# A change to a kernel

A Trainium2 kernel in raw Bass. Each change is traced through the code before it is run; then its result is given, and at the end why.

## The inputs

From the reference program:

~~~python
D_MODEL = 1024
BATCH = 1
SEQ = 256
DEPTH = 2
GRID_W = 64
CTX_LEN = 256
N_MIXERS = 2
N_POOL_LAYERS = (DEPTH + 1) // 2
N_DELTA_LAYERS = DEPTH // 2
NORM_EPS = 1e-6
POOL_WINDOWS = (2, 4, 8, 16)
N_POOL_GROUPS = 4
POOL_GROUP = D_MODEL // N_POOL_GROUPS
DN_HEADS = 8
DN_HEAD_DIM = D_MODEL // DN_HEADS
DN_CONV = 5
DN_CHUNK = 64
PEER_HEADS = 8
PEER_KEY_DIM = 256
PEER_N_KEYS = 128
PEER_N_EXPERTS = PEER_N_KEYS ** 2
PEER_TOPK = 16
PEER_BLOCK = 128
kernel_name = "hybrid_pool_deltanet_peer_dit"
_drawn_inputs = setup_inputs
def setup_inputs(seed: int = 0) -> dict:
    key = jax.random.key(seed)
    ks = jax.random.split(key, 24)
    D = D_MODEL
    f32 = jnp.float32
    nrm = lambda k, shape, s: jax.random.normal(k, shape, f32) * s
    dt = jnp.exp(jax.random.uniform(ks[13], (N_DELTA_LAYERS, 2, DN_HEADS), f32,
                                    minval=float(np.log(1e-3)), maxval=float(np.log(1e-1))))
    return {
        "x": nrm(ks[0], (BATCH, SEQ, D), 1.0),
        "c": nrm(ks[1], (BATCH, D), 1.0),
        "ctx": nrm(ks[2], (BATCH, CTX_LEN, D), 1.0),
        "c_ctx": nrm(ks[3], (D,), 1.0),
        "mod_w": nrm(ks[4], (DEPTH, D, 6 * D), 0.5 * D ** -0.5),
        "mod_b": nrm(ks[5], (DEPTH, 6 * D), 0.02),
        "norm1_g": 1.0 + nrm(ks[6], (DEPTH, D), 0.02),
        "norm2_g": 1.0 + nrm(ks[7], (DEPTH, D), 0.02),
        "pool_w": nrm(ks[8], (N_POOL_LAYERS, N_POOL_GROUPS, POOL_GROUP, POOL_GROUP), POOL_GROUP ** -0.5),
        "pool_scale": 1.0 + nrm(ks[9], (N_POOL_LAYERS, D), 0.1),
        "dn_w_in": nrm(ks[10], (N_DELTA_LAYERS, D, 4 * D + 4 * DN_HEADS), D ** -0.5),
        "dn_conv_w": nrm(ks[11], (N_DELTA_LAYERS, DN_CONV, 3 * D), DN_CONV ** -0.5),
        "dn_a_log": jnp.log(jax.random.uniform(ks[12], (N_DELTA_LAYERS, 2, DN_HEADS), f32, minval=1.0, maxval=16.0)),
        "dn_dt_bias": dt + jnp.log(-jnp.expm1(-dt)),
        "dn_norm_g": 1.0 + nrm(ks[14], (N_DELTA_LAYERS, DN_HEAD_DIM), 0.02),
        "dn_w_out": nrm(ks[15], (N_DELTA_LAYERS, D, D), D ** -0.5),
        "peer_wq": nrm(ks[16], (DEPTH, D, PEER_HEADS * PEER_KEY_DIM), D ** -0.5),
        "peer_keys": nrm(ks[17], (DEPTH, PEER_HEADS, 2, PEER_N_KEYS, PEER_KEY_DIM // 2), (PEER_KEY_DIM // 2) ** -0.5),
        "peer_u": nrm(ks[18], (DEPTH, PEER_N_EXPERTS, D), D ** -0.5),
        "peer_v": nrm(ks[19], (DEPTH, PEER_N_EXPERTS, D), 0.5),
        "final_g": 1.0 + nrm(ks[20], (D,), 0.02),
    }
def setup_inputs(seed=0):
    import zlib
    import numpy as np
    out = dict(_drawn_inputs(seed))
    spreads = {}
    factors = {'ctx': 3.055,
     'c_ctx': 4.378,
     'norm1_g': 4.146,
     'norm2_g': 3.287,
     'dn_norm_g': 8.0,
     'final_g': 2.952}
    for name, (base, spread) in spreads.items():
        noise = np.random.default_rng([zlib.crc32(name.encode()), seed]).standard_normal(out[name].shape)
        drawn = base * np.exp(spread * noise) if base else spread * noise
        out[name] = __import__('jax').numpy.asarray(drawn.astype(out[name].dtype))
    for name, factor in factors.items():
        out[name] = (out[name] * factor).astype(out[name].dtype)
    return out
~~~

## The kernel

This version passes the check below. Parts that the changes do not touch are left out, as marked.

~~~python
from contextlib import ExitStack
import numpy as np
import concourse.bass as bass
import concourse.mybir as mybir
F32 = mybir.dt.float32
F32R = mybir.dt.float32r
BF16 = mybir.dt.bfloat16
U32 = mybir.dt.uint32
I32 = mybir.dt.int32
ACT = mybir.ActivationFunctionType
ALU = mybir.AluOpType
AX = mybir.AxisListType
P = 128
D = 1024
NC = D // P
T = 256
# ... lines 17 to 21 left out
HEADS = 8
# ... lines 23 to 42 left out
AHEAD = 2
# ... lines 44 to 55 left out
def build(nc, a, out):
    ctx = ExitStack()
    with ctx:
        def sb(name, shape, dt=F32):
            return ctx.enter_context(nc.sbuf_tensor(name, shape, dt))
        def sem(name):
            return ctx.enter_context(nc.semaphore(name))
# ... lines 63 to 136 left out
        CH = P // 2
        NV = 2 * HEADS
# ... lines 139 to 141 left out
        BE = at(21504, NV, CH)
        EE = at(22528, NV, 2, CH)
        X = at(24576, NV, CH)
        UM = at(25600, 2, HEADS, P)
        WT = at(27648, 2, 2, HEADS, CH)
        KG = at(29696, 2, HEADS, P)
        DA = at(31744, NV, CH)
        DC = X
        AE = {2: [g4[d].rearrange("p (a b) -> p a b", a=HEADS) for d in range(2)],
              3: [DA[:, HEADS * d:HEADS * d + HEADS, :] for d in range(2)]}
        QG = {2: at(12288, 2, 2, HEADS, CH), 3: at(6144, 2, 2, HEADS, CH)}
        bt = at(20480, 2, HEADS)
        ident_b = at(20640, CH).bitcast(BF16)
        amask_b = at(20704, 2 * P).bitcast(BF16)[:, 0:4 * CH].rearrange("p (a b) -> p a b", a=4)
# ... lines 156 to 164 left out
        o_stats = EE.rearrange("p v a i -> p (v a i)")[:, 0:5 * 2 * HEADS].rearrange("p (k s h) -> p k s h", k=5, s=2)
# ... lines 166 to 168 left out
        C_EYE, C_STRICT, C_INCL, C_E0, C_LEV = 0, 1, 3, 5, 7
        def full_mask(i):
            return masks[:, P * i:P * (i + 1)]
        def chunk_mask(i, n=1):
            o = 5 * P + CH * i
            return masks[:, o:o + CH * n].rearrange("p (a b) -> p a b", a=n)
        BODIES = [(b // 2, (b % 2, 1 - b % 2)) for b in range(4)]
        GROUPS = [(0, 0), (1, 0), (0, 1), (1, 1)]
        def slot_of(b, st):
            return (b + st) % 2
        def slot_tokens(s, i):
            t0 = P * s if i == 0 else P * (1 - s) + CH
            return slice(t0, t0 + CH)
        def half(st, d):
            cc = st if d == 0 else 1 - st
            return cc, slice(CH * cc, CH * cc + CH)
        keys = region(80, (NQ, NKEYS))
        rt = region(108, (1024,))
        top_idx = region(105, (16, 3 * TOPK))
        top = [region(104, (16, TOPK))] + [top_idx[:, :, q * TOPK:(q + 1) * TOPK] for q in (2, 0, 1)]
        qT = region(96, (NQ, T))
        ytok = region(8, (NT, D))
        sq_c = region(16, (NC, T))
        hn_c = region(24, (NC, T))
        nrm_c = region(32, (NC, T))
        inv_c = region(40, (T,))
        std_c = region(41, (T,))
        h_ctx = region(24, (NC, T))
        sc = region(112, (2 * HEADS, 2, NKEYS))
        pY = ctx.enter_context(nc.psum_tensor("pY", [P, 4, 512], F32))
        pS_pair = ctx.enter_context(nc.psum_tensor("pS", [P, 2, 512], F32))
        pG_pair = ctx.enter_context(nc.psum_tensor("pG", [P, 2, 512], F32))
        pS = [pS_pair[:, i] for i in range(2)]
        pG = [pG_pair[:, i] for i in range(2)]
# ... lines 203 to 208 stand in the diff
        hi_ready = sem("hi_ready")
        lo_ready = sem("lo_ready")
        block_done = sem("block_done")
        evacuated = sem("evacuated")
        consts_in = sem("consts_in")
        cvec_in = sem("cvec_in")
        ident_in = sem("ident_in")
        c_hi = sem("c_hi")
        c_lo = sem("c_lo")
        mod_hi = sem("mod_hi")
        mod_lo = sem("mod_lo")
        tokens_in = [sem("ctx_tokens_in"), sem("x_tokens_in")]
        pool_w_in = sem("pool_w_in")
        window_in = [sem("ctx_window_in"), sem("x_window_in")]
        c_spilled = sem("c_spilled")
        chunks_ready = sem("chunks_ready")
        x_chunks = sem("x_chunks")
        x_hat = sem("x_hat")
        z_mm = sem("z_mm")
        z_sb = sem("z_sb")
        ready = sem("ready")
        silu_done = sem("silu_done")
        mod_in = [sem(f"mod_in{i}") for i in range(MOD_RING)]
        mod_done = sem("mod_done")
        row_ready = sem("row_ready")
        mods_T = sem("mods_T")
        mod_ready = sem("mod_ready")
        c_major_ready = sem("c_major_ready")
        c_row_out = sem("c_row_out")
        c_rows_in = sem("c_rows_in")
        mod_tile_in = sem("mod_tile_in")
# ... lines 240 to 300 left out
        def span_at(n):
            i = n if n < N_SPAN else n - N_SPAN
            return i // BITS, 2 * (i % QUAD) + i % BITS // QUAD
        def mod_slot(j):
            if j < RING:
                return raw[j][:, :, :].rearrange("p c e -> p (c e)").rearrange("p (c e) -> p c e", c=2)
            return region(44 + 4 * j, (2, GRP))
        U_PICKS = NE - RING - N_SPAN - N_HALF
        U_ROUTE = RING * 2 * HEADS
        NEG = -3.0e38
        consts2_in = sem("consts2_in")
        c_in = sem("c_in")
        ab_mm = sem("ab_mm")
        tap_first = sem("tap_first")
        silu_c = sem("silu_c")
        l2_sq = sem("l2_sq")
        l2_mm = sem("l2_mm")
        gl_x = sem("gl_x")
        gl_e = sem("gl_e")
        gl_done = sem("gl_done")
        logs_in = sem("logs_in")
        beta_in = sem("beta_in")
        tabs_built = sem("tabs_built")
        small_mm = sem("small_mm")
        trans_mm = sem("trans_mm")
        kt_sb = sem("kt_sb")
        vt_sb = sem("vt_sb")
        kk_mm = sem("kk_mm")
        tabs = sem("tabs")
        ex_ready = sem("ex_ready")
        diag = sem("diag")
        arg_mm = sem("arg_mm")
# ... lines 333 to 339 stand in the diff
        arg2_mm = sem("arg2_mm")
        ae1 = sem("ae1")
        ae2 = sem("ae2")
        att = sem("att")
        qb_mm = sem("qb_mm")
        er = sem("er")
        qg = sem("qg")
        kg = sem("kg")
        rp = sem("rp")
        x_ready = sem("x_ready")
        e_mm = sem("e_mm")
        e_sb = sem("e_sb")
        ew = sem("ew")
        w_mm = sem("w_mm")
        wt_sb = sem("wt_sb")
        u_mm = sem("u_mm")
        u_sb = sem("u_sb")
        ws_mm = sem("ws_mm")
        vn = sem("vn")
        ds_mm = sem("ds_mm")
        s_upd = sem("s_upd")
        o_done = sem("o_done")
        q_sq_in = sem("q_sq_in")
        o_sq = sem("o_sq")
        q_mm = sem("q_mm")
        o_added = sem("o_added")
        o_var_in = sem("o_var_in")
        o_std = sem("o_std")
        o_scaled = sem("o_scaled")
        o_T = sem("o_T")
        o_norm = sem("o_norm")
        y_res = sem("y_res")
        block = ctx.enter_context(nc.Block())
        KD = 2 * L0
        NKV = 2 * HEADS
# ... lines 375 to 380 stand in the diff
            def loop(self, i, per):
                self.base, self.i, self.per, self.start = self.n, i, per, self.n
            def end(self, trips):
                assert self.n - self.base == self.per, (self.n - self.base, self.per)
                self.n, self.base = self.base + self.per * trips, None
            def link(self, ins):
                self.mark(ins)
                self.wait()
            def mark(self, ins):
                self.n += 1
                ins.then_inc(self.s, 1)
            def wait(self):
                self.eng.wait_ge(self.s, self.n if self.base is None else self.i * self.per + self.n)
        @block.sync
        def _(sp):
            sp.dma_start(c_vec, a["cT"]).then_inc(cvec_in, 16)
            def adaln_weights(n0, n1):
                for c in range(MOD_RING * n0, MOD_RING * n1):
                    if n0:
                        sp.wait_ge(mod_lo, c - MOD_RING + 1)
                    sp.dma_start(mod_slot(c % MOD_RING), a["mod_wT"][c]).then_inc(mod_in[c % MOD_RING], 16)
            sp.dma_start(ident[:, :], a["ident"]).then_inc(ident_in, 16)
            adaln_weights(0, 1)
            for dst, src in ((small[:, 0:DEPTH * NMOD], a["mod_bT"]),
                             (small[:, 96:96 + 2 * DEPTH * NC], a["gainT"]),
                             (pool_scale, a["pool_scaleT"])):
                sp.dma_start(dst, src).then_inc(consts_in, 16)
            sp.dma_start(res[1], a["ctxT"]).then_inc(tokens_in[0], 16)
            adaln_weights(1, 2)
            sp.dma_start(pool_w, a["pool_wT"]).then_inc(pool_w_in, 16)
            sp.dma_start(window[:, 8:16, :], a["window"][:, 8:16, :]).then_inc(window_in[0], 16)
# ... lines 412 to 452 left out
            stream(KD, W_IN + HEADS, NKV)
            stream(KD + NKV, W_IN, NIN)
            stream(KD + NKV + NIN, W_OUT, NC)
# ... lines 456 to 461 left out
        def _(act):
# ... lines 463 to 475 left out
            def norm_root(k):
# ... lines 477 to 479 left out
                s.activation(norm_std[k] if k < 4 else std_c if k == 4 else std, pG[1 if k < 3 else 0][:, 0:T], ACT.Sqrt,
                             bias=eps[:, :]).then_inc(std_ready, 1)
            def split_hi(n, k0, j):
# ... lines 483 to 487 left out
                s.copy(hi[slot][:, :, :], raw[slot][:, :, :]).then_inc(hi_ready, 1)
            def h_high(src, q):
                s.copy(h_hi[:, 4 * q:4 * q + 4, :], src[:, 4 * q:4 * q + 4, :]).then_inc(h_hi_ready, 1)
            def peer(g, k0, e0, last, after=None):
                preload(ACT.Gelu)
                def q_blocks(b0, nb):
                    with act.Fori(0, nb // RING) as n:
                        for j in range(RING):
                            split_hi(n, k0 + b0, j + AHEAD)
                            act.wait_ge(block_done, RING * n + (k0 + b0 + j + 1 + RING))
                            s.copy(qT[:, bass.ds(RING * n + (b0 + j), 1), :], pS[j % 2][:, 0:T].unsqueeze(1)).then_inc(evacuated, 1)
# ... lines 499 to 510 left out
                def u_blocks(b0, nb):
                    with act.Fori(0, nb // RING) as n:
                        for j in range(RING):
                            split_hi(n, k0 + NQ + b0, j + AHEAD)
                            act.wait_ge(block_done, RING * n + (k0 + NQ + b0 + j + 1 + RING))
                            s.activation(buf[:, bass.ds(RING * n + (b0 + j), 1), :], pS[j % 2][:, 0:T].unsqueeze(1), ACT.Gelu).then_inc(evacuated, 1)
                act.wait_ge(spilled, (32, 48, 64)[g])
                u_blocks(0, U_ROUTE)
                for j in range(RING):
# ... lines 520 to 525 left out
                    s.activation(buf[:, U_ROUTE + j, :], pY[:, j, 0:T], ACT.Gelu).then_inc(evacuated, 1)
# ... lines 527 to 536 left out
                def u_gelu(b):
                    act.wait_ge(block_done, k0 + NQ + b + 1 + RING)
                    s.activation(buf[:, b, :], pS[b % 2][:, 0:T], ACT.Gelu).then_inc(evacuated, 1)
# ... lines 540 to 557 left out
                def v_body(n, b0, peel):
                    for j in range(RING):
                        b = RING * n + (b0 + j) if n is not None else b0 + j
                        act.wait_ge(block_done, b + (kv + 1))
                        s.copy(w_h(j), buf[:, bass.ds(b, 1), :] if n is not None else buf[:, b:b + 1, :]).then_inc(w_hi, 1)
# ... lines 563 to 573 left out
                s.copy(ytok[:, 0, :], pY[:, 0:2, :].rearrange("p a b -> p (a b)")).then_inc(y_tok, 1)
# ... lines 575 to 581 left out
            def mod_parts(*groups):
                for c in (RING * m + j for m in groups for j in range(RING)):
# ... lines 584 to 586 left out
                    s.copy(hi[c % RING][:, :, :].rearrange("p c e -> p (c e)"), mod_slot(c % MOD_RING).rearrange("p c e -> p (c e)")).then_inc(mod_hi, 1)
            def mod_rows(*groups):
                for m in groups:
                    act.wait_ge(mod_done, m * RING + RING + MOD_RING)
                    s.copy(row[m % 2], pS[m % 2][0:4, :]).then_inc(row_ready, 1)
            def to_sbuf(k, *groups):
                for w in groups:
                    act.wait_ge(z_mm, 4 * k + w + 1)
                    s.copy(z_tok[1 - k][:, w].rearrange("p r c -> p (r c)"), pY[:, w, :]).then_inc(z_sb, 1)
            act.wait_ge(silu_done, 1)
            cs = small[:, 128:128 + 2 * NC].rearrange("p (c b) -> p c b", b=2)
            s.copy(c_parts[:, :, 0:2], cs).then_inc(c_hi, 1)
# ... lines 599 to 632 left out
            for f in range(2):
                to_sbuf(1, 2 * f, 2 * f + 1)
                act.wait_ge(chunks_ready, 4 + 2 * f + 2)
                s.copy(h_hi[:, 4 * f:4 * f + 4, :], nrm[:, 4 * f:4 * f + 4, :]).then_inc(h_hi_ready, 1)
# ... lines 637 to 639 left out
            def conv_blocks(k0, e0, w0, dst, nb, after=(None, None)):
# ... lines 641 to 647 left out
                def gate(n, i):
                    act.wait_ge(evacuated, RING * n + (2 + e0 + RING * i + RING))
# ... lines 650 to 661 left out
            KZ, EZ = KD + NKV + 3 * HEADS, E2 + NKV + 3 * HEADS
            def early_z(j):
                act.wait_ge(block_done, KZ + j + 1 + RING)
                s.copy(zs[:, j:j + 1, :], pS[j % 2][:, 0:T].unsqueeze(1)).then_inc(evacuated, 1)
            act.wait_ge(consts2_in, 16 * 7)
            conv_blocks(KD, E2, HEADS, conv_c, NKV,
                        (lambda: norm(5, res[0], lambda: act.wait_ge(fin_ready, 2)), lambda: norm_root(5)))
            act.wait_ge(silu_c, NKV // RING)
# ... lines 670 to 679 left out
            conv_blocks(KD + NKV, E2 + NKV, 0, conv_x, 3 * HEADS, (decay_logs, lambda: None))
            s.activation(k_sq[1], conv_x[:, HEADS:2 * HEADS], ACT.Square).then_inc(l2_sq, 1)
            for j in range(AHEAD):
                split_hi(None, KZ, j + AHEAD)
                early_z(j)
            act.wait_ge(l2_mm, 1)
            act.wait_ge(gl_done, 1)
            s.activation(logs, pG[1][:, P:P + 32].rearrange("p (a h) -> p a h", a=4), ACT.Ln, bias=eps[:, :], scale=float(D)).then_inc(logs_in, 1)
            preload(ACT.Exp)
            act.wait_ge(tabs_built, 1)
            s.activation(beta, lb_b, ACT.Exp).then_inc(beta_in, 1)
            def prepare(b, ph):
                if b % 2 == 0:
                    if b:
                        act.wait_ge(kg, b)
                    for t in range(2):
                        for f in range(2):
                            act.wait_ge(trans_mm, 2 * (b + t) + f + 1)
                            s.copy(KT[:, t, 4 * f:4 * f + 4], pY[:, f, :].rearrange("p (h i) -> p h i", i=P)).then_inc(kt_sb, 1)
                act.wait_ge(tabs, b + 1)
                s.activation(ex[:, b % 2], tab[:, b % 2], ACT.Exp).then_inc(ex_ready, 1)
                act.wait_ge(be1, b + 1)
                for d in range(2):
                    x = BE[:, HEADS * d:HEADS * d + HEADS, :]
                    s.activation(x, x, ACT.Exp).then_inc(be2, 1)
                if ph:
                    act.wait_ge(ae1, b - 1)
                    for d in range(2):
                        s.activation(AE[b][d], AE[b][d], ACT.Exp).then_inc(ae2, 1)
                    act.wait_ge(qb_mm, 2 * (b - 2) + 1)
                    s.activation(QG[b][:, 0], pY[:, 0:2, :].rearrange("p c (h i) -> p c h i", i=CH), ACT.Exp).then_inc(er, 1)
# ... lines 711 to 719 stand in the diff
            def levels(b):
                for lv in range(4):
# ... lines 722 to 728 stand in the diff
                    act.wait_ge(w_mm, 2 * b + q + 1)
                    for cc in range(2):
                        i = s.copy(WT[:, cc, :, 4 * q:4 * q + 4, :], pY[:, 2 * q + cc, :].rearrange("p (d h i) -> p d h i", d=2, h=4))
                    i.then_inc(wt_sb, 1)
            for b, (ph, tiles) in enumerate(BODIES):
                prepare(b, ph)
                levels(b)
            act.wait_ge(u_mm, 8)
            s.activation(q_sq, conv_x[:, 0:HEADS], ACT.Square).then_inc(q_sq_in, 1)
            preload(ACT.Silu)
            s.activation(zs[:, 0:RING], zs[:, 0:RING], ACT.Silu)
            kz = NKV + 3 * HEADS + RING
            def o_square(st, q):
                act.wait_ge(o_added, 2 * st + q + 1)
                s_ = slot_of(3, st)
                s.activation(o_sqs[:, s_, 4 * q:4 * q + 4], o_tok[:, s_, 4 * q:4 * q + 4], ACT.Square).then_inc(o_sq, 1)
            def o_roots(st, q):
                act.wait_ge(o_var_in, 2 * st + q + 1)
                s_ = slot_of(3, st)
                s.activation(o_root[:, s_, 4 * q:4 * q + 4], o_var[:, s_, 4 * q:4 * q + 4], ACT.Sqrt, bias=eps_q[:, :], scale=float(NC)).then_inc(o_std, 1)
            for j in range(RING):
                split_hi(None, KD + kz, j + AHEAD)
                act.wait_ge(block_done, KD + kz + j + 1 + RING)
                s.activation(zs[:, RING + j:RING + j + 1, :], pY[:, 3, 0:T].unsqueeze(1), ACT.Silu).then_inc(evacuated, 1)
                if j == 1:
                    act.wait_ge(kg, 4)
                    o_square(0, 0)
                    o_square(0, 1)
            preload(ACT.Sqrt)
            o_roots(0, 0)
            o_roots(0, 1)
# ... lines 760 to 762 left out
            for f in range(2):
                act.wait_ge(o_norm, f + 1)
                s.copy(h_hi[:, 4 * f:4 * f + 4, :], o_ch[:, 4 * f:4 * f + 4, :]).then_inc(h_hi_ready, 1)
            def square(c0, c1):
                s.activation(sq[:, c0:c1, :], res[0][:, c0:c1, :], ACT.Square).then_inc(squares, 1)
            for j in range(NC):
                split_hi(None, KD + NKV + NIN, j + AHEAD)
# ... lines 770 to 786 left out
        def _(ve):
# ... lines 788 to 801 left out
            def front_mods(k, s0, s1):
                ve.wait_ge(mods_T, 8 * s1)
                mods_add(0, s0 * NC, s1 * NC, pG[0][:, 16 * s0:16 * s1])
# ... lines 805 to 817 left out
            def norm_x(part):
# ... lines 819 to 821 left out
                elif part == 1:
# ... lines 823 to 829 left out
            def norm_ctx(part):
# ... lines 831 to 833 left out
                elif part == 1:
# ... lines 835 to 853 left out
            def y_moved(c):
                return (pS, pG)[c // 4][c // 2 % 2][:, (c % 2) * T:(c % 2) * T + T]
# ... lines 856 to 905 left out
            def route_unit(u, n, part):
# ... lines 907 to 920 left out
                elif part == 1:
# ... lines 922 to 927 left out
                elif part == 2:
# ... lines 929 to 944 left out
            def peer(g, k0, e0, last):
# ... lines 946 to 978 left out
                for i, st in enumerate(steps):
# ... lines 980 to 997 left out
                def gate_columns():
# ... lines 999 to 1001 left out
                    v.tensor_copy(pick_pairs[:, :, 0:OCTET], pairs(octets(pG[0][:, 0:T])))
                    v.tensor_copy(pick_pairs[:, :, OCTET:], pairs(octets(pG[0][:, T:2 * T])[:, :, QUAD:]))
                    link(v.tensor_copy(part3_pairs, pairs(octets(pG[1][:, 0:T])[:, :, QUAD:])))
# ... lines 1005 to 1041 left out
                ve.wait_ge(evacuated, 2 + e0 + NQ + NE)
# ... lines 1043 to 1096 left out
            def post_steps():
# ... lines 1098 to 1119 left out
                def gather(which, tile, hs, part):
# ... lines 1121 to 1124 left out
                    def f(g):
# ... lines 1126 to 1128 left out
                        elif part == 1:
                            link(v.tensor_tensor(hotm, hot, lst.unsqueeze(2).to_broadcast([P, HEADS // 2, TOPK, TOPK]), ALU.mult))
                        else:
                            link(v.tensor_reduce(dst.rearrange("p (h k) -> p h k", h=HEADS // 2), hotm, AX.X, ALU.add))
                    return f
                def softmax_out(g):
                    ve.wait_ge(exp_done, g + 1)
                    link(v.tensor_reduce(g16, val, AX.X, ALU.add))
# ... lines 1137 to 1172 left out
            def conv_section(c0, w0, dst, nb):
                with ve.Fori(0, nb // RING) as n:
                    ch.loop(n, RING * 3)
                    for j in range(RING):
# ... lines 1177 to 1184 left out
                        ins.then_inc(evacuated, 1)
# ... lines 1186 to 1192 left out
            conv_section(2 * RING, HEADS + 2 * RING, conv_c[:, 2 * RING:], NKV - 2 * RING)
# ... lines 1194 to 1196 left out
            link(v.tensor_tensor(glog, pG[1][:, 0:P].rearrange("p (a b) -> p a b", a=4), rows(0), ALU.mult))
# ... lines 1198 to 1202 left out
            link(v.tensor_copy(amask_b, chunk_mask(C_STRICT, 4)))
            conv_section(NKV, 0, conv_x[:, 0:2 * RING], 2 * RING)
# ... lines 1205 to 1216 left out
            v.memset(state[1], 0.0).then_inc(s_upd, 1)
            conv_section(NKV + 2 * RING, 2 * RING, conv_x[:, 2 * RING:], 3 * HEADS - 2 * RING)
# ... lines 1219 to 1227 left out
            eye = chunk_mask(C_EYE)
            def spread_rows(dst, col, signal):
                for d in range(2):
                    i = v.tensor_tensor(dst[:, HEADS * d:HEADS * d + HEADS, :], eye.to_broadcast([P, HEADS, CH]),
                                        col[:, d].unsqueeze(2).to_broadcast([P, HEADS, CH]), ALU.mult)
                i.then_inc(signal, 1)
            def of_dir(x, d):
                return x[:, HEADS * d:HEADS * d + HEADS, :]
# ... lines 1236 to 1240 left out
            def scan_update(b, st, q):
# ... lines 1242 to 1246 left out
                for d in range(2):
                    cc, _ = half(st, d)
                    for hh in range(4):
                        h = 4 * q + hh
                        i = v.scalar_tensor_tensor(state[d][:, h, :], state[d][:, h, :], ex[:, b % 2, d, 2 + cc, h:h + 1],
                                                   pG[d][:, P * hh:P * hh + P], ALU.mult, ALU.add)
                i.then_inc(s_upd, 1)
# ... lines 1254 to 1260 left out
            def output_stats(st, q):
# ... lines 1262 to 1264 left out
                link(v.tensor_reduce(o_sum[:, s_, c], o_sqs[:, s_, c], AX.X, ALU.add))
# ... lines 1266 to 1273 left out
            def output_gated(st, q):
# ... lines 1275 to 1278 left out
                for i in range(2):
                    tok = slot_tokens(s_, i)
                    ins = v.scalar_tensor_tensor(o_ch[:, c, tok], y[:, :, CH * i:CH * i + CH], out_g[:, 0:1], zs[:, c, tok], ALU.mult, ALU.mult)
# ... lines 1282 to 1285 left out
            def prepare(b, ph):
                scan = b > 0
                sm = (pY[:, 0, 0:64] if b else pG[0][:, 0:64]).rearrange("p (d k h) -> p d k h", d=2, k=4)
# ... lines 1289 to 1300 left out
                if ph:
# ... lines 1302 to 1305 left out
                    ve.wait_ge(arg_mm, b)
                spread_rows(DA, tb[:, :, 0], diag)
                if scan:
                    scan_vn(b - 1, 0, 0)
                    scan_vn(b - 1, 0, 1)
                if b % 2 == 0:
                    for t in range(2):
                        for f in range(2):
                            ve.wait_ge(trans_mm, 2 * (b + t) + f + 1)
                            v.tensor_copy(VT[:, t, 4 * f:4 * f + 4], pY[:, 2 + f, :].rearrange("p (h i) -> p h i", i=P)).then_inc(vt_sb, 1)
                if scan:
                    scan_update(b - 1, 0, 0)
                ve.wait_ge(arg_mm, b + 1)
                if b:
                    ve.wait_ge(u_mm, 2 * b)
                for d in range(2):
                    i = v.tensor_tensor(of_dir(BE, d), by_head(pY[:, d]), bt[:, d].unsqueeze(2).to_broadcast([P, HEADS, CH]), ALU.subtract)
                i.then_inc(be1, 1)
                if b in (1, 2):
                    scan_update(b - 1, 0, 1)
                if b == 2:
                    scan_vn(1, 1, 0)
                ve.wait_ge(kk_mm, b + 1)
                for d in range(2):
                    ve.wait_ge(be2, 2 * b + d + 1)
                    i = v.scalar_tensor_tensor(of_dir(BE, d), by_head(pY[:, 2 + d]), -1.0, of_dir(BE, d), ALU.mult, ALU.mult)
                ch.mark(i)
                if b == 1:
                    scan_vn(0, 1, 0)
                    scan_vn(0, 1, 1)
                ch.wait()
                link(v.tensor_tensor(BE, BE, eye.to_broadcast([P, NV, CH]), ALU.add))
# ... lines 1338 to 1343 stand in the diff
                if b > 1:
                    scan_vn(b - 1, 1, 1)
                if ph:
                    ve.wait_ge(w_mm, 2 * b)
                    spread_rows(DC, ctab, diag2)
                if scan:
                    scan_update(b - 1, 1, 0)
                if ph:
                    ve.wait_ge(arg2_mm, b - 1)
                    for d in range(2):
                        i = v.tensor_tensor(AE[b][d], by_head(pY[:, d]), bt[:, d].unsqueeze(2).to_broadcast([P, HEADS, CH]), ALU.subtract)
                    i.then_inc(ae1, 1)
                if scan:
                    scan_update(b - 1, 1, 1)
                if ph:
                    ve.wait_ge(kq_mm, b - 1)
                    for d in range(2):
                        ve.wait_ge(ae2, 2 * (b - 2) + d + 1)
# ... lines 1362 to 1376 stand in the diff
                for gi, (d, q) in enumerate(GROUPS):
                    g = HEADS * d + 4 * q
                    ve.wait_ge(e_mm, 20 * b + 16 + gi + 1)
                    per_row = lambda x: x[:, 4 * q:4 * q + 4].unsqueeze(2).to_broadcast([P, 4, CH])
                    v.tensor_tensor(X[:, g:g + 4, :], four(pY[:, gi]), per_row(ex[:, b % 2, d, 0]), ALU.mult)
                    v.tensor_tensor(BE[:, g:g + 4, :], four(pY[:, gi]), per_row(beta[:, b, d]), ALU.mult).then_inc(ew, 1)
                for q in range(2):
                    ve.wait_ge(u_mm, 2 * b + q + 1)
                    for st in range(2):
                        i = v.tensor_copy(UM[:, st, 4 * q:4 * q + 4, :], banks[2 * q + st].rearrange("p (h t) -> p h t", h=4))
                    i.then_inc(u_sb, 1)
            for b, (ph, tiles) in enumerate(BODIES):
                prepare(b, ph)
                levels(b, ph)
            for q in range(2):
                scan_vn(3, 0, q)
            ve.wait_ge(q_mm, 1)
            link(v.tensor_copy(q_sum, pY[:, 0, 0:2 * HEADS].rearrange("p (s h) -> p s h", s=2)))
            for q in range(2):
                scan_update(3, 0, q)
            for q in range(2):
                scan_vn(3, 1, q)
            output_stats(0, 0)
            output_stats(0, 1)
            add_output(3, 1, 0)
            output_scaled(0, 0)
            output_scaled(0, 1)
            output_stats(1, 0)
            add_output(3, 1, 1)
            output_scaled(1, 0)
            ve.wait_ge(evacuated, E3 + 2 - NC)
            output_gated(0, 0)
# ... lines 1409 to 1414 left out
            ve.wait_ge(lo_ready, KD + NKV + NIN + AHEAD + RING)
# ... lines 1416 to 1418 left out
            for j in range(NC):
                split_lo(None, KD + NKV + NIN, j + AHEAD)
                ve.wait_ge(block_done, KD + NKV + NIN + j + 1 + RING)
                x = res[0][:, j, :]
                v.scalar_tensor_tensor(x, pS[j % 2][:, 0:T], gate1[:, j:j + 1], x, ALU.mult, ALU.add).then_inc(evacuated, 1)
                ve.wait_ge(evacuated, E3 - NC + 2 + j + 1)
# ... lines 1425 to 1453 left out
        def _(pool):
# ... lines 1455 to 1474 left out
            def sum_squares(k, x):
                pool.wait_ge(squares, k + 1)
                for i, half in enumerate((4, 2, 1)):
# ... lines 1478 to 1516 left out
            pool.dma_start(masks[:, 0:5 * P + 17 * CH], a["masks"]).then_inc(consts2_in, 16)
# ... lines 1518 to 1524 left out
            lo_blocks(KD, NKV + NIN - RING)
            for b, (ph, tiles) in enumerate(BODIES):
                if ph:
# ... lines 1528 to 1533 left out
                pool.wait_ge(kt_sb, 4 * (ph + 1))
# ... lines 1535 to 1540 left out
            lo_blocks(KD + NKV + NIN - RING, RING)
# ... lines 1542 to 1556 left out
        def _(pe):
# ... lines 1558 to 1564 left out
            def products(*groups):
                for m in groups:
                    if m >= 2:
                        pe.wait_ge(row_ready, m - 1)
                    for j in range(RING):
                        pe.wait_ge(mod_lo, RING * m + j + 1)
                        for c in range(2):
                            for p, part in enumerate((hi[j], lo[j])):
# ... lines 1573 to 1575 left out
            def to_channels(*groups):
                for m in groups:
# ... lines 1578 to 1580 left out
                    for q in range(GRP // P):
                        t_.matmul(pG[0][:, 8 * m + 2 * q:8 * m + 2 * q + 2], row[m % 2][:, q * P:(q + 1) * P], both_parts,
                                  start=True, stop=True, skip_group_check=True).then_inc(mods_T, 1)
            def norm(k):
# ... lines 1585 to 1591 left out
                for c in range(nc):
                    mm = t_.matmul(pG[1 if k < 3 else 0][:, 0:T], ones_mean, (norm_sq[k] if k < 4 else sq_c if k == 4 else sq)[:, c, :],
# ... lines 1594 to 1636 left out
            t_.matmul(pS[0][:, 0:2], ones_mean, inv_d[:, :].to_broadcast([P, 2]), start=True, stop=True).then_inc(evacuated, 2)
            def s_block(n, k0, e0, j, out, banks, split=None):
                slot = (k0 + j) % RING
                pe.wait_ge(lo_ready, RING * n + (k0 + j + 1 + RING) if n is not None else k0 + j + 1 + RING)
                pe.wait_ge(evacuated, RING * n + (e0 + j + 3 - banks) if n is not None else e0 + j + 3 - banks)
# ... lines 1642 to 1657 left out
            def y_transposed(g):
                pe.wait_ge(y_tok, 2 * (g + 1))
                for c in range(NC):
                    for r in range(NT):
                        bank = (pS, pG)[c // 4][c // 2 % 2] if g == 1 else pY[:, c // 2]
                        mm = t_.transpose(bank[:, (c % 2) * T + r * P:(c % 2) * T + (r + 1) * P],
# ... lines 1664 to 1668 left out
            def peer(g, k0, e0, last):
# ... lines 1670 to 1679 left out
                pe.wait_ge(evacuated, 2 + e0 + NQ)
# ... lines 1681 to 1702 left out
                for dst, x in ((pG[0][:, 0:T], gi2), (pG[0][:, T:2 * T], gi1), (pG[1][:, 0:T], gate3)):
# ... lines 1704 to 1760 left out
                for o in range(N_OCT):
                    if o == 1:
                        pe.wait_ge(evacuated, 2 + e0 + NQ + NE)
# ... lines 1764 to 1791 left out
            def ab_project(k):
                for r in range(NT):
                    for c in range(NC):
                        mm = t_.matmul(pG[1][:, (2 * k + r) * 32:(2 * k + r + 1) * 32], (nrm if k else h_ctx)[:, c, r * P:(r + 1) * P], w_ab[:, c, :],
# ... lines 1796 to 1798 left out
            for j in range(RING):
                s_block(None, KD, E2, j, pY[:, j, 0:T], RING, None if j else 2)
                if j == 0:
                    y_transposed(1)
            conv_blocks(KD + RING, E2 + RING, RING)
            norm(5)
            conv_blocks(KD + 2 * RING, E2 + 2 * RING, NKV - 2 * RING)
# ... lines 1806 to 1810 left out
            conv_blocks(KD + NKV, E2 + NKV, 3 * HEADS)
            def early_z(j):
                s_block(None, KD + NKV + 3 * HEADS, E2 + NKV + 3 * HEADS, j, pS[j % 2][:, 0:T], 2)
# ... lines 1814 to 1816 left out
            for i in range(4):
                for h in range(HEADS):
                    mm = t_.matmul(pG[1][:, P + HEADS * i + h:P + HEADS * i + h + 1], k_sq[i // 2][:, h, (i % 2) * P:(i % 2 + 1) * P], inv_d[:, :],
                                   start=True, stop=True, skip_group_check=True)
            mm.then_inc(l2_mm, 1)
            def late_z(j):
                k = NKV + 3 * HEADS + RING
                s_block(None, KD + k, E2 + k, j, pY[:, 3, 0:T], 1)
            def query_sums():
                for h in range(HEADS):
                    for s_ in range(2):
                        for i, r in enumerate(HALVES):
                            mm = mm1(pY[r, 0, HEADS * s_ + h:HEADS * s_ + h + 1], q_sq[:, h, slot_tokens(s_, i)], w_q[:, :])
                mm.then_inc(q_mm, 1)
            def output_channels(st, q):
                s_ = slot_of(3, st)
                pe.wait_ge(o_scaled, 2 * st + q + 1)
                for hh in range(4):
                    mm = t_.transpose(pY[:, 2 * st + q, P * hh:P * hh + P], o_tok[:, s_, 4 * q + hh, :], ident[:, :])
                mm.then_inc(o_T, 1)
            def mm1(o, l, x, start=True, stop=True):
                return t_.matmul(o, l, x, start=start, stop=stop, skip_group_check=True)
            HALVES = [slice(0, CH), slice(CH, P)]
            def scan_ws(b, st, q):
# ... lines 1841 to 1843 left out
                pe.wait_ge(s_upd, max(1, n))
                for hh in range(4):
                    for d in range(2):
                        cc, r = half(st, d)
                        mm = mm1(pS[q][r, P * hh:P * hh + P], WT[:, cc, d, 4 * q + hh, :], state[d][:, 4 * q + hh, :])
                mm.then_inc(ws_mm, 1)
            def scan_ds(b, st, q):
                n = 4 * b + 2 * st + q
                ph, tiles = BODIES[b]
                pe.wait_ge(vn, n + 1)
                pe.wait_ge(s_upd, min(n + 1, 15))
                pe.wait_ge(kg, b + 1)
                if ph:
                    pe.wait_ge(att, b - 1)
                    pe.wait_ge(qg, 2 * (b - 1))
                    for hh in range(4):
                        for d in range(2):
                            cc, r = half(st, d)
                            mm1(pS[q][r, P * hh:P * hh + P], QG[b][:, d, cc, 4 * q + hh, :], state[d][:, 4 * q + hh, :], stop=False)
                        for d in range(2):
                            _, r = half(st, d)
                            mm = mm1(pS[q][r, P * hh:P * hh + P], AE[b][d][r, 4 * q + hh, :], UM[r, st, 4 * q + hh, :], start=False)
# ... lines 1866 to 1868 left out
                for hh in range(4):
                    for d in range(2):
                        _, r = half(st, d)
                        h = 4 * q + hh
                        mm = mm1(pG[d][:, P * hh:P * hh + P], KG[r, d, h, :], UM[r, st, h, :])
                mm.then_inc(ds_mm, 1)
            def inner(b, d):
                ph, tiles = BODIES[b]
                kx = conv_x[:, HEADS:2 * HEADS] if ph else conv_c[:, 0:HEADS]
                t0 = tiles[d] * P
                return kx, [slice(t0 + CH * cc, t0 + CH * cc + CH) for cc in range(2)]
            def prepare(b, ph, tiles):
# ... lines 1881 to 1883 left out
                for d in range(2):
                    g_ = glog[:, tiles[d] + 2 * ph, 16 * d:16 * d + 8]
                    for k, m in enumerate((M_CUM + d, M_CHUNK, M_SEG, M_SEG + 1)):
                        o = 32 * d + 8 * k
                        mm = mm1(pY[:, 0, o:o + 8] if b else pG[0][:, o:o + 8], full_mask(m), g_)
# ... lines 1889 to 1892 left out
                if b % 2 == 0:
                    kx, vx = (conv_x[:, HEADS:2 * HEADS], conv_x[:, 2 * HEADS:]) if ph else (conv_c[:, 0:HEADS], conv_c[:, HEADS:])
# ... lines 1895 to 1905 left out
                pe.wait_ge(kt_sb, 4 * ph + 4)
                pe.wait_ge(vt_sb, 4 * ph + 4)
                for d in range(2):
                    kx, cols = inner(b, d)
                    for h in range(HEADS):
                        for cc, r in enumerate(HALVES):
                            mm = mm1(pY[r, 2 + d, CH * h:CH * h + CH], kx[:, h, cols[cc]], kx[:, h, cols[cc]])
# ... lines 1913 to 1916 left out
                for d in range(2):
                    o = by_head(pY[:, d])
                    mm1(o, full_mask(M_CHUNK), DA[:, HEADS * d:HEADS * d + HEADS, :], stop=False)
                    mm = mm1(o, ident_b, amask_b[:, d:d + 1, :].to_broadcast([P, HEADS, CH]), start=False)
# ... lines 1921 to 1923 left out
                        early_z(j)
                if scan:
                    scan_ds(b - 1, 0, 1)
                    scan_ws(b - 1, 1, 0)
                if b == 2:
                    scan_ws(1, 1, 1)
                    scan_ds(1, 1, 0)
                if ph:
                    pe.wait_ge(b_ready, b + 1)
                    for d in range(2):
                        kx, cols = inner(b, d)
                        for h in range(HEADS):
                            for cc, r in enumerate(HALVES):
                                mm = mm1(pY[r, 2 + d, CH * h:CH * h + CH], kx[:, h, cols[cc]], conv_x[:, h, cols[cc]])
                    mm.then_inc(kq_mm, 1)
                if b in (1, 3):
                    scan_ws(b - 1, 1, 1)
                    scan_ds(b - 1, 1, 0)
                if ph:
                    pe.wait_ge(diag2, b - 1)
                    for d in range(2):
                        o = by_head(pY[:, d])
                        mm1(o, full_mask(M_CHUNK), DC[:, HEADS * d:HEADS * d + HEADS, :], stop=False)
                        mm = mm1(o, ident_b, amask_b[:, 2 + d:3 + d, :].to_broadcast([P, HEADS, CH]), start=False)
                    mm.then_inc(arg2_mm, 1)
                if ph:
                    scan_ds(b - 1, 1, 1)
                def columns(d, bank):
                    for cc in range(2):
                        mm = mm1(by_head(pY[:, bank + cc]), full_mask(M_SEG + cc), DC[:, HEADS * d:HEADS * d + HEADS, :])
                    mm.then_inc(qb_mm, 1)
# ... lines 1955 to 1968 stand in the diff
                if b == 1:
                    scan_ds(0, 1, 1)
            def levels(b, ph, tiles):
                pe.wait_ge(et_sb, 2 * b + 2)
                for lv in range(5):
                    for gi, (d, q) in enumerate(GROUPS):
# ... lines 1975 to 1982 stand in the diff
                        mm.then_inc(rp, 1)
                    if lv == 0 and ph:
                        pe.wait_ge(er, 2 * (b - 1))
                    for gi, (d, q) in enumerate(GROUPS):
                        g = HEADS * d + 4 * q
# ... lines 1988 to 1998 stand in the diff
                    for d in range(2):
                        for hh in range(4):
                            for cc, r in enumerate(HALVES):
                                o = T * d + CH * hh
                                mm = mm1(pY[:, 2 * q + cc, o:o + CH], KT[r, tiles[d], 4 * q + hh, :], X[r, HEADS * d + 4 * q + hh, :])
                    mm.then_inc(w_mm, 1)
                    for d in range(2):
                        for hh in range(4):
                            for st in range(2):
                                _, r = half(st, d)
                                mm = mm1(banks[2 * q + st][r, P * hh:P * hh + P], BE[r, HEADS * d + 4 * q + hh, :], VT[r, tiles[d], 4 * q + hh, :])
                    mm.then_inc(u_mm, 1)
            pe.wait_ge(gl_done, 1)
            pe.wait_ge(silu_c, (NKV + 3 * HEADS) // RING)
            for b, (ph, tiles) in enumerate(BODIES):
                prepare(b, ph, tiles)
                levels(b, ph, tiles)
            pe.wait_ge(wt_sb, 8)
            for st in range(2):
                for q in range(2):
                    scan_ws(3, st, q)
                for q in range(2):
                    late_z(2 * st + q)
                    if st == 0 and q == 0:
                        pe.wait_ge(q_sq_in, 1)
                        query_sums()
                    scan_ds(3, st, q)
                if st:
                    output_channels(0, 0)
                    output_channels(0, 1)
            pe.wait_ge(evacuated, E3 + 2 - NC)
            output_channels(1, 0)
            output_channels(1, 1)
            def square_sum(count, c):
                pe.wait_ge(squares, count)
                return t_.matmul(pG[0][:, 0:T], ones_mean, sq[:, c, :], start=(c == 0), stop=(c == NC - 1), skip_group_check=True)
            for j in range(NC):
                s_block(None, KD + NKV + NIN, E3 - NC, j, pS[j % 2][:, 0:T], 2, None if j else 4)
# ... lines 2037 to 2048 left out
def chunk_masks():
# ... lines 2050 to 2060 left out
    for lv in range(1, 6):
        m += [level(2 ** lv, 0), level(2 ** lv, 1)]
# ... lines 2063 to 2131 left out
~~~

## The check

Each version is built for the chip and then run in the instruction-level simulator with its race detector on. The run must end, and the outputs must be finite and agree with the reference within bounds. A version can fail by a data race, a semaphore race, a deadlock, NaN or inf, wrong values, a read of memory that it has not written, or a refusal by the build. The simulator fills memory that was never written with NaN and refuses most reads of bytes that still belong to an earlier tile.

## Change 1, to the kernel above

~~~diff
--- before.py
+++ after.py
@@ -203,6 +203,8 @@
         banks = [pS[0], pS[1], pG[0], pG[1]]
         def by_head(bank):
             return bank.rearrange("p (h i) -> p h i", h=HEADS)
+        def four(bank):
+            return bank[:, 0:T].rearrange("p (h i) -> p h i", h=4)
         ones_mean = inv_d[:, :].to_broadcast([P, P])
         q_weight = w_q[:, :].to_broadcast([P, P])
         raw_in = [sem(f"raw_in{i}") for i in range(RING)]
@@ -333,7 +335,6 @@
         be1 = sem("be1")
         be2 = sem("be2")
         b_ready = sem("b_ready")
-        et_mm = sem("et_mm")
         et_sb = sem("et_sb")
         kq_mm = sem("kq_mm")
         diag2 = sem("diag2")
@@ -375,6 +376,7 @@
         K2 = KD + NKV + NIN + NC
         E2 = 2 * (NQ + NE)
         E3 = E2 + NKV + NIN + NC
+        EZ0 = E2 + NKV + 3 * HEADS
         class Chain:
             def __init__(self, eng, s):
                 self.eng, self.s, self.n, self.base = eng, s, 0, None
@@ -711,9 +713,6 @@
                 if b == 0:
                     for j in range(AHEAD, RING):
                         early_z(j)
-                act.wait_ge(et_mm, b + 1)
-                for d in range(2):
-                    s.copy(EE[:, HEADS * d:HEADS * d + HEADS, 1, :], by_head(pG[d] if ph else pY[:, d])).then_inc(et_sb, 1)
                 if ph:
                     act.wait_ge(qb_mm, 2 * (b - 2) + 2)
                     s.activation(QG[b][:, 1], pY[:, 2:4, :].rearrange("p c (h i) -> p c h i", i=CH), ACT.Exp).then_inc(er, 1)
@@ -722,7 +721,7 @@
                     for gi, (d, q) in enumerate(GROUPS):
                         act.wait_ge(e_mm, 20 * b + 4 * lv + gi + 1)
                         g = HEADS * d + 4 * q
-                        s.copy(EE[:, g:g + 4].rearrange("p v a i -> p (v a i)"), pY[:, gi, :]).then_inc(e_sb, 1)
+                        s.copy(EE[:, g:g + 4, 1, :], four(pY[:, gi])).then_inc(e_sb, 1)
                     if b == 0 and lv < AHEAD:
                         split_hi(None, KZ + RING, lv)
                 for q in range(2):
@@ -1338,6 +1337,9 @@
                 for d in range(2):
                     i = v.tensor_tensor(of_dir(EE[:, :, 0], d), of_dir(BE, d), chunk_mask(C_E0 + d).to_broadcast([P, HEADS, CH]), ALU.mult)
                 i.then_inc(b_ready, 1)
+                ve.wait_ge(b_ready, b + 1)
+                for d in range(2):
+                    v.transpose(of_dir(EE[:, :, 1], d), of_dir(EE[:, :, 0], d)).then_inc(et_sb, 1)
                 if b == 3:
                     scan_update(2, 0, 1)
                     scan_vn(2, 1, 0)
@@ -1362,15 +1364,17 @@
                         i = v.tensor_tensor(AE[b][d], by_head(pY[:, 2 + d]), AE[b][d], ALU.mult)
                     i.then_inc(att, 1)
             def levels(b, ph):
-                four = lambda bank: bank[:, 0:T].rearrange("p (h i) -> p h i", h=4)
                 if ph:
                     ve.wait_ge(qb_mm, 2 * (b - 2) + 2)
                 for lv in range(5):
+                    if lv:
+                        for gi, (d, q) in enumerate(GROUPS):
+                            g = HEADS * d + 4 * q
+                            ve.wait_ge(e_sb, 16 * b + 4 * lv - 4 + gi + 1)
+                            v.transpose(EE[:, g:g + 4, 0, :], EE[:, g:g + 4, 1, :])
                     for gi, (d, q) in enumerate(GROUPS):
                         g = HEADS * d + 4 * q
                         ve.wait_ge(rp, 20 * b + 4 * lv + gi + 1)
-                        if lv:
-                            ve.wait_ge(e_mm, 20 * b + 4 * lv - 4 + gi + 1)
                         v.tensor_tensor(X[:, g:g + 4, :], four(banks[gi]), chunk_mask(C_LEV + 2 * lv + d).to_broadcast([P, 4, CH]), ALU.mult).then_inc(x_ready, 1)
                 ve.wait_ge(ex_ready, b + 1)
                 ve.wait_ge(beta_in, 1)
@@ -1955,14 +1959,6 @@
                 if ph:
                     pe.wait_ge(ae1, b - 1)
                     columns(0, 0)
-                pe.wait_ge(b_ready, b + 1)
-                if ph:
-                    pe.wait_ge(s_upd, 4 * b + 1)
-                for d in range(2):
-                    for h in range(HEADS):
-                        for r in HALVES:
-                            mm = mm1((pG[d] if ph else pY[:, d])[r, CH * h:CH * h + CH], EE[r, HEADS * d + h, 0, :], chunk_mask(C_EYE)[r, 0, :])
-                mm.then_inc(et_mm, 1)
                 if ph:
                     pe.wait_ge(att, b - 1)
                     columns(1, 2)
@@ -1975,8 +1971,12 @@
                         g = HEADS * d + 4 * q
                         if lv:
                             pe.wait_ge(e_sb, 16 * b + 4 * (lv - 1) + gi + 1)
-                        elif b == 1 and gi == 2:
-                            pe.wait_ge(s_upd, 5)
+                        elif b == 0 and gi < 2:
+                            pe.wait_ge(evacuated, EZ0 + 2 + AHEAD + gi + 1)
+                        elif b == 3 and gi < 2:
+                            pe.wait_ge(s_upd, 4 * b + gi)
+                        elif b and gi == 2:
+                            pe.wait_ge(s_upd, 4 * b + 1)
                         for hh in range(4):
                             for r in HALVES:
                                 mm = mm1(banks[gi][r, CH * hh:CH * hh + CH], BE[r, g + hh, :], EE[r, g + hh, 1, :])
@@ -1988,11 +1988,8 @@
                         pe.wait_ge(x_ready, 20 * b + 4 * lv + gi + 1)
                         for hh in range(4):
                             for r in HALVES:
-                                o = P * hh if lv < 4 else CH * hh
-                                mm = mm1(pY[r, gi, o:o + CH], X[r, g + hh, :], EE[r, g + hh, 0, :])
-                            if lv < 4:
-                                for r in HALVES:
-                                    mm = mm1(pY[r, gi, P * hh + CH:P * hh + P], EE[r, g + hh, 0, :], X[r, g + hh, :])
+                                e, x = EE[r, g + hh, 0, :], X[r, g + hh, :]
+                                mm = mm1(pY[r, gi, CH * hh:CH * hh + CH], *((e, x) if lv < 4 else (x, e)))
                         mm.then_inc(e_mm, 1)
                 for q in range(2):
                     pe.wait_ge(ew, 4 * b + 2 * q + 2)
~~~

### Trace

1. Hunks in order.
 - `four` moves to build level. It views columns 0:256 of a bank as 4x64.
 - Semaphore `et_mm` goes, and `EZ0 = E2+NKV+3*HEADS` is new.
 - ScalarE: the `et_mm` wait and the two copies into `EE[...,1,:]` go. The level copy now moves 256 columns of `pY[:,gi]` into slot 1 only.
 - VectorE prepare: a wait on `b_ready` and two transposes from EE slot 0 to slot 1, each incrementing `et_sb`.
 - VectorE levels: for lv>=1, a wait on `e_sb` and a transpose from slot 1 to slot 0 for each group. The `e_mm` wait goes.
 - TensorE prepare: the eye matmuls into pG or pY go, with their waits on `b_ready` and `s_upd`.
 - TensorE levels: new lv=0 waits on `evacuated` and `s_upd`. There is one product per half, E.T@X for lv<4 and X.T@E for lv=4.

2. Algebra. A matmul gives lhsT.T @ rhs. The old slot 0 was X.T@E and the old slot 1 was E.T@X, its transpose. The new code computes E.T@X into slot 1 and takes slot 0 from it by transposing. Level 4 computes X.T@E, as the old slot-0 product did. VectorE reads it through `four(pY[:,gi])`, columns 0:256, which the matmuls write at `CH*hh`. The shapes match.

3. Does a VectorE transpose cover a 64x64 chunk? The Trainium skill's VectorE page says it transposes only independent 32x32 blocks. So the off-diagonal 32-blocks of each chunk would stay where they are, and the result is right only if they are zero. The level masks are built for `2 ** lv`, lv 1..5. Level 0 uses mask size 2, level 3 uses 16 and level 4 uses 32. By that naming (the body of `level` is not printed), E starts in 2x2 blocks and has 4, 8, 16 and 32 after levels 0, 1, 2 and 3. The last transpose is at the head of lv=4 and handles 32x32 diagonal blocks. The half at partitions 0:64 has its diagonal blocks at (0:32, 0:32) and (32:64, 32:64), both aligned to the grid; the half 64:128 is alike. Masked zeros times finite values give zeros off those blocks. The 64-wide result is never transposed.

4. Operand form. `of_dir(EE[:, :, 1], d)` is [128, 8, 64] with inner runs of 64, and the group form is [128, 4, 64]. Both are in SBUF, multiples of 32 each way, with every run two blocks. Whether the builder takes the 3-D form is not printed; the engine streams the free elements in access-pattern order, so 32-element groups stay within one head. There is one input, so no quadrant mismatch arises.

5. Prepare chain. `i.then_inc(b_ready, 1)` is followed by `ve.wait_ge(b_ready, b + 1)` before the transpose reads slot 0, so the same-engine read after write has its semaphore. The transposes give `et_sb` 2 per body: 2, 4, 6, 8. TensorE waits for `2*b+2` before any level matmul. That also stands in for the removed `b_ready` wait. For ph bodies another `b_ready` wait remains before kq.

6. Can slot 1 be overwritten early in prepare(b)? Its last readers on TensorE in body b-1 are the lv=4 `rp` matmuls. VectorE waited for `rp` to 20(b-1)+20 there. ScalarE's last writes reached `e_sb` 16(b-1)+16, which the lv=4 transposes wait for. Ordered.

7. Middle trip, b=1, lv=2, gi=1. VectorE waits for `e_sb` 16+8-4+2=22. ScalarE signals that after `e_mm` 20+4+2=26, hence TensorE has read slot 0 and X of level 1. So the slot-0 write and the later X write are both safe, and the removed `e_mm` wait is subsumed. TensorE reads slot 0 after `x_ready` 20+8+2=30. The transpose carries no increment of its own: is its write covered? All four transposes precede the X multiply that increments `x_ready` on the same VectorE queue. That queue is strict FIFO, and the page says the next op does not start until the pipe empties. The caveat about stale data concerns an unsignalled consumer on VectorE itself; here the consumer waits for a later instruction's completion. Covered.

8. ScalarE's next slot-1 write at level 2 waits for `e_mm`, whose matmul waited for `x_ready`, after VectorE's transposes read slot 1. Covered. Last trip, b=3, lv=4: `e_sb` 61..64, and ScalarE produces 16*4=64. No cycle forms, since all four level 3 results depend only on level 3 `x_ready`.

9. Removed ordering at b=0. The old `et_sb` came from ScalarE after `early_z(2)` and `early_z(3)` emptied pS[0] and pS[1]. New waits: `EZ0+2+AHEAD+gi+1` gives EZ0+5 and EZ0+6. Evacuation j leaves EZ0+2+j+1, so j=2 gives EZ0+5 and j=3 gives EZ0+6. They match banks 0 and 1. pG[1] was read by ScalarE's Ln into `logs`; that precedes the Exp increments of `be2`, which VectorE awaits before `et_sb`. pG[0]'s small tables are read earlier on VectorE than `et_sb`. All four banks are free.

10. b=1 and b=2. `s_upd` has one memset increment, so update n leaves n+2. The last update for body b is n=4b-1, giving 4b+1: 5 and 9. `elif b and gi == 2` waits for exactly these before pG[0]; gi=3 follows. pS[0] and pS[1] were read by `scan_vn`, and the `scan_ds` calls awaited `vn`.

11. b=3. pS also carries the outputs of scan body 2, read by VectorE in lines left out around `scan_update`. gi<2 waits for `s_upd` 12 and 13. If that read followed the increment, would a race appear? TensorE still does `pe.wait_ge(att, b - 1)` before `columns(1, 2)`, and VectorE marks `att` after `scan_update(b - 1, 1, 1)`. That closes it whichever order the hidden lines have.

12. pY at level 0. For b=0 and b=1, banks 0 and 1 (arg) and 2 and 3 (kk) are read by VectorE before `et_sb`. For ph bodies the query columns are read by ScalarE into QG, and TensorE waits for `er` 2(b-1) before the first e matmul. Different gi use different banks, so ScalarE's copy of one bank does not meet a TensorE write to it: the rewrite at lv+1 follows `x_ready`, itself after all four `e_sb`.

13. The alias `o_stats` on EE is used after body 3, when the lv=4 `e_mm` waits have passed. No remaining printed line names `et_mm`.

14. Weighing. No fault is found on the printed lines. The riskiest access is the block-only transpose of 64-wide chunks; `for lv in range(1, 6)` with the last transpose ahead of level 4 limits it to 32-blocks. Its visibility to TensorE is closed by the `x_ready` increment behind it. The remaining doubt is the builder's handling of the 3-D transpose operand. The forecast is that the version passes.

Verdict before the run: it passes the check (chance of passing: 85 in 100).

### Result

The version passed the check. It also gave the right result on a Trainium2 chip.

## Why change 1 passed

A near version failed with a data race:

~~~text
PsumBankConflict: PSUM bank conflict (core 0): PE WRITE(pS) and the earlier Activation READ(pS) both use PSUM bank 4, partitions 0-31, and nothing orders them: the earlier instruction is Activation instruction #1491 and engine PE is only synchronized with Activation instructions through #1490.
Prior Instruction I-2653 : ACT TensorCopy wait:S[block_done]>=591 out=[dt.float32@buf_set+8704:[[32768, 128], [1, 256]]] in=[dt.float32@pS_set:[[1024, 128], [1, 256]]]  update:S[evacuated]++1
[cut]
~~~

From that version to this one:

~~~diff
--- before.py
+++ after.py
@@ -377,4 +377,5 @@
         E2 = 2 * (NQ + NE)
         E3 = E2 + NKV + NIN + NC
+        EZ0 = E2 + NKV + 3 * HEADS
         class Chain:
             def __init__(self, eng, s):
@@ -1370,6 +1371,6 @@
                         for gi, (d, q) in enumerate(GROUPS):
                             g = HEADS * d + 4 * q
-                            ve.wait_ge(e_mm, 20 * b + 4 * lv - 4 + gi + 1)
-                            v.transpose(EE[:, g:g + 4, 0, :], four(pY[:, gi]))
+                            ve.wait_ge(e_sb, 16 * b + 4 * lv - 4 + gi + 1)
+                            v.transpose(EE[:, g:g + 4, 0, :], EE[:, g:g + 4, 1, :])
                     for gi, (d, q) in enumerate(GROUPS):
                         g = HEADS * d + 4 * q
@@ -1971,4 +1972,6 @@
                         if lv:
                             pe.wait_ge(e_sb, 16 * b + 4 * (lv - 1) + gi + 1)
+                        elif b == 0 and gi < 2:
+                            pe.wait_ge(evacuated, EZ0 + 2 + AHEAD + gi + 1)
                         elif b == 3 and gi < 2:
                             pe.wait_ge(s_upd, 4 * b + gi)
~~~

The easiest break is in body 0, level 0. The old `et_sb` came from a ScalarE copy placed after `early_z(2)` and `early_z(3)`, so TensorE's wait on `et_sb` also covered their reads of pS. Now VectorE increments `et_sb` after waiting only for ScalarE's earlier `be2`; that orders nothing about those reads.

The line that restores the order is `pe.wait_ge(evacuated, EZ0 + 2 + AHEAD + gi + 1)`. `early_z(j)` leaves EZ0+2+j+1, so gi=0 waits for EZ0+5 (j=2, pS[0]) and gi=1 for EZ0+6 (j=3, pS[1]).

The near version lacked it. Its message names a PE write of pS against an ACT `TensorCopy` with `S[evacuated]++1` in bank 4, with PE synchronised only one instruction short (#1490 against #1491). Bank 4 is pS[0] if pY holds banks 0 to 3, so the pair is likely `early_z(2)` against the gi=0 product. The bank rule is in the message and the Trainium skill's PSUM page.

That version also transposed from `four(pY[:, gi])` while ScalarE copied the same bank. Both waited only for `e_mm`, likely a second conflict, not named by the message. Reading EE slot 1 after `e_sb` removes it.

The 32x32-block transpose suffices because its last use precedes level 4.

The trace in hindsight. Step 9 decided it; its EZ0+5 and EZ0+6 recount correctly. Step 7 says "the next op does not start until the pipe empties"; the VectorE page adds that a next op that is not held starts earlier. Coverage rests instead on the queue being strict FIFO, with `x_ready` incremented by a later instruction. Step 11 holds for a read made inside or before `scan_update(b - 1, 1, 1)`, which `att` covers; the body-2 output read is not printed, but the printed lines from that call to `att`, and those of `levels`, hold no such read. Step 3 rested on the unprinted body of `level`, and step 9's small-table read on left-out lines. The result settles that the build takes the 3-D transpose operands and that values are right in both the simulator and the chip run.

To carry over. When the producer of a semaphore moves to another engine, list what the old producer's queue position also ordered, such as earlier PSUM bank reads, and check that each is still ordered before the bank is rewritten.
